# A change to a kernel

A Trainium2 kernel in Tile. Each change is traced through the code before it is run; then its result is given, and at the end why.

## The inputs

From the reference program:

~~~python
D_MODEL = 1024
BATCH = 1
SEQ = 2048
DEPTH = 1
CHUNK = 64
QBLOCK = 128
HEAD_DIM = 64
MIX_WIDTH = D_MODEL
A_HEADS = 4
A_WIDTH = A_HEADS * 2 * HEAD_DIM
B_HEADS = 8
B_WIDTH = B_HEADS * HEAD_DIM
IN_WIDTH = 6 * 512
D_FF = ((8 * D_MODEL // 3 + 255) // 256) * 256
PLE_DIM = 256
ROPE_THETA = 10000.0
LN_EPS = 1e-5
DEEPNORM_ALPHA = (2.0 * DEPTH) ** 0.25
DEEPNORM_BETA = (8.0 * DEPTH) ** -0.25
kernel_name = "hymba_diff_stickbreak_deepnorm_encoder"
_first_inputs = setup_inputs
_narrow_inputs = setup_inputs
~~~

The reference program's inputs, by name, type and shape:

~~~text
x: float32 [1, 2048, 1024]
p: float32 [1, 1, 2048, 256]
ln_emb_g: float32 [1024]
ln_emb_b: float32 [1024]
w_in: float32 [1, 1024, 3072]
lam_q1: float32 [1, 64]
lam_k1: float32 [1, 64]
lam_q2: float32 [1, 64]
lam_k2: float32 [1, 64]
subln_g: float32 [1, 128]
w_out: float32 [1, 1024, 1024]
ln1_g: float32 [1, 1024]
ln1_b: float32 [1, 1024]
w_ffn_gate: float32 [1, 1024, 2816]
w_ffn_up: float32 [1, 1024, 2816]
w_ffn_down: float32 [1, 2816, 1024]
ln2_g: float32 [1, 1024]
ln2_b: float32 [1, 1024]
w_ple_gate: float32 [1, 1024, 1024]
b_ple_gate: float32 [1, 1024]
w_ple_proj: float32 [1, 256, 1024]
ln3_g: float32 [1, 1024]
ln3_b: float32 [1, 1024]
~~~

## The kernel

This version passes the check below. Parts that the changes do not touch are left out, as marked.

~~~python
import math
from contextlib import ExitStack
import numpy as np
import concourse.bass as bass
import concourse.tile as tile
from concourse import mybir
from concourse.masks import make_identity
F32 = mybir.dt.float32
F32R = mybir.dt.float32r
BF16 = mybir.dt.bfloat16
AF = mybir.ActivationFunctionType
ALU = mybir.AluOpType
AX = mybir.AxisListType
PSUM = bass.MemoryType.PSUM
DRAM = bass.MemoryType.DRAM
S = 2048
D = 1024
KT = D // 128
FF = 2816
NF = FF // 128
PLE = 256
TG = 512
NTG = S // TG
EPS = 1e-5
ALPHA = 2.0 ** 0.25
NEG = -1e30
# ... lines 27 to 33 stand in the diff
        self.sizes = dict((id(p), n) for p, n in pools)
        self.i = 0
    def tile(self, shape, dtype, name, tag):
        p = self.slots[self.i % len(self.slots)]
        self.i += 1
        return p.tile(shape, dtype, name=name, tag=tag, bufs=self.sizes[id(p)])
class Order:
    def __init__(self, tc):
        self.tc = tc
    def after(self, later, earlier):
        self.tc.add_manual_dep(later, earlier, mybir.DependencyInfo(
            mybir.DependencyClass.NoSync, mybir.DependencyReason.DATA), reason="Order")
    def traced(self, since):
        res = []
# ... lines 48 to 55 left out
class Pace(Order):
    def __init__(self, tc, share, slack):
        super().__init__(tc)
        self.share, self.slack = share, slack
        self.marks, self.end = [], 0.0
        self.at, self.n = 0.0, 0
    def lead(self, g):
# ... lines 63 to 69 stand in the diff
            new = self.traced(last)
            last = new[0].name if new else last
            while self.n < len(self.marks) - 1 and self.marks[self.n + 1][0] <= pos:
                self.n += 1
            if pos > 0:
# ... lines 75 to 92 stand in the diff
    nc = tc.nc
    vec, act, pe, pool, sync = nc.vector, nc.scalar, nc.tensor, nc.gpsimd, nc.sync
    def f(t):
        return t.bitcast(F32)
    def pools(es, side="left"):
        return lambda n, bufs, **kw: es.enter_context(
            tc.tile_pool(name=n, bufs=bufs, reuse_waits="tile", side=side, **kw))
    const = ctx.enter_context(tc.tile_pool(name="const", bufs=1))
    dram = ctx.enter_context(tc.tile_pool(name="scratch", bufs=1, space=DRAM))
    h0_d = dram.tile([S, D], F32, name="h0_d")
    qA_d = dram.tile([8, 2, 64, S], F32, name="qA_d")
    kA_d = dram.tile([8, 2, 64, S], F32, name="kA_d")
    qB_d = dram.tile([8, 2, 64, S], F32, name="qB_d")
    kB_d = dram.tile([8, 2, 64, S], F32, name="kB_d")
# ... lines 107 to 112 stand in the diff
    vec.tensor_copy(identb, ident)
    maskA = const.tile([128, 64], BF16, name="maskA")
# ... lines 115 to 126 left out
    scrap = const.tile([128, 1], F32, name="scrap")
    neglam = const.tile([128, 1], F32, name="neglam")
    gs2 = const.tile([128, 1], F32, name="gs2")
    with tc.tile_pool(name="lamp", bufs=1) as lp:
# ... lines 131 to 134 left out
        vec.tensor_tensor(out=pr, in0=lam[:, 0:4:2], in1=lam[:, 1:4:2], op=ALU.mult)
        sm = lp.tile([128, 2], F32, name="sm")
        vec.tensor_reduce(out=sm, in_=pr, axis=AX.X, op=ALU.add)
        ee = lp.tile([128, 2], F32, name="ee")
        act.activation(out=ee, in_=sm, func=AF.Exp)
        vec.tensor_tensor(out=neglam, in0=ee[:, 1:2], in1=ee[:, 0:1], op=ALU.subtract)
        vec.tensor_scalar(out=neglam, in0=neglam, scalar1=-LAM_INIT, scalar2=None, op0=ALU.add)
        gcol = lp.tile([128, 1], F32, name="gcol")
        sync.dma_start(out=gcol, in_=a["subln_g"])
        vec.tensor_scalar(out=gs2, in0=gcol, scalar1=(1.0 - LAM_INIT) * RS, scalar2=None, op0=ALU.mult)
    pl = pools(ctx)
    rp, wpa, hp0 = pl("raw", 3), pl("wa", 5), pl("hT", 8)
    acc, gu, att, avp = (pl(n, b, space=PSUM) for n, b in (("acc", 2), ("gu", 2), ("att", 3), ("avp", 1)))
    four = Ring((acc, 2), (gu, 2))
    tables = Tables(tc, scrap, epst)
    def bank(p, shape, name):
        return p.tile(shape, F32, name=name, tag="bank")
    def mm3(ps, lh, ll, rh, rl, first, last):
        pe.matmul(ps, lh, rh, start=first, stop=False)
        pe.matmul(ps, lh, rl, start=False, stop=False)
        pe.matmul(ps, ll, rh, start=False, stop=last)
    def split(src, hi, lo, lo_eng=None, scale=None):
        if scale is None:
            act.activation(out=hi, in_=src, func=AF.Copy)
            (lo_eng or vec).tensor_tensor(out=lo, in0=src, in1=f(hi), op=ALU.subtract)
        else:
            act.activation(out=hi, in_=src, func=AF.Copy, scale=scale)
            (lo_eng or vec).scalar_tensor_tensor(out=lo, in0=src, scalar=scale, in1=f(hi),
                                                 op0=ALU.mult, op1=ALU.subtract)
    def load_gb(gp, *names):
        res = []
        for name in names:
            row = []
            for i in range(2):
                t = gp.tile([128, 512], F32, name="gb", tag="gb")
                sync.dma_start(out=t, in_=a[name][:, 512 * i:512 * i + 512].to_broadcast([128, 512]))
                row.append(t)
            res.append(row)
        return res
    hs = [slice(0, 512), slice(512, 1024)]
    def layer_norm(sp, src, dst, g, b):
        st = sp.tile([128, 2, 6], F32, name="st", tag="st")
        for j in range(2):
            vec.bn_stats(out=st[:, j], in_=src[:, hs[j]])
        mv = sp.tile([128, 2], F32, name="mv", tag="mv")
        vec.bn_aggr(out=mv, in_=st)
        rstd = sp.tile([128, 2], F32, name="rstd", tag="rstd")
        pool.tensor_tensor(out=rstd[:, 1:2], in0=mv[:, 1:2], in1=epst, op=ALU.add)
        pool.tensor_tensor(out=rstd[:, 0:1], in0=rstd[:, 1:2], in1=mhalf[:, 0:1], op=ALU.pow)
        for j in range(2):
            vec.scalar_tensor_tensor(out=src[:, hs[j]], in0=src[:, hs[j]], scalar=mv[:, 0:1], in1=g[j],
                                     op0=ALU.subtract, op1=ALU.mult)
# ... lines 187 to 194 stand in the diff
                pe.transpose(ps[:, 128 * j:128 * j + 128], src_tiles[j][:, 128 * k:128 * k + 128], ident)
# ... lines 196 to 202 stand in the diff
        sync.dma_start(out=raw, in_=src)
        w = wp.tile([128, 2] + n, F32R, name="w", tag=tag)
        split(raw, w[:, 0], w[:, 1], lo_eng=pool)
        return w
# ... lines 207 to 212 stand in the diff
            s = min(st, key=lambda s: s[3] + (1 - s[3]) * s[2] / s[1])
            try:
                cost = next(s[0])
                s[2] += cost
# ... lines 217 to 290 stand in the diff
        es_, ls = {}, {}
        for m in (1, 0):
            qt = kp.tile([128, 2, QG], F32R, name="qt", tag="qt", bufs=4)
            for r in range(2):
                sync.dma_start(out=f(qt[64 * r:64 * r + 64]),
# ... lines 296 to 303 stand in the diff
                sync.dma_start(out=f(kt), in_=kA_d[2 * h + m, :, :, k0:k0 + 512].rearrange("s d t -> (s d) t"))
# ... lines 305 to 311 stand in the diff
                    if diag:
                        pe.matmul(ps[:, w - 64:w], identb, maskA, start=False, stop=True)
                    e0 = k0 % 1024
                    vec.tensor_scalar(out=es_[m, t][k0 // 1024][:, e0:e0 + w], in0=ps[:, :w], scalar1=-1.0,
                                      scalar2=mx[t][:, i - 1:i] if i else 3.0e38, op0=ALU.mult, op1=ALU.min,
                                      accum_out=mx[t][:, i:i + 1])
                    yield w * 2 / 2400
            for t in range(2):
# ... lines 320 to 326 stand in the diff
                    l = l[:, 2:3]
                ls[m, t] = l[:, 0:1]
        l0s = sp.tile([128, 2], F32, name="l0s", tag="l0s")
        for t in range(2):
            r = sp.tile([128, 1], F32, name="r", tag="r")
            vec.reciprocal(out=r, in_=ls[1, t])
            vec.scalar_tensor_tensor(out=r, in0=ls[0, t], scalar=neglam, in1=r, op0=ALU.mult, op1=ALU.mult)
            vec.tensor_scalar(out=l0s[:, t:t + 1], in0=ls[0, t], scalar1=RS, scalar2=None, op0=ALU.mult)
            for i, (e0, e1) in enumerate(zip(es_[0, t], es_[1, t])):
                ks = slice(0, min(nk[t] - 1024 * i, 1024))
# ... lines 337 to 349 stand in the diff
                    if i + u <= q0 // 128 + j:
                        k = i + u
                        pe.transpose(ps[:, u, 128 * j:128 * j + 128],
                                     ws[j][k // 8][:, 128 * (k % 8):128 * (k % 8) + 128], ident)
# ... lines 354 to 361 left out
        for i in range(0, last + 1, 2):
# ... lines 363 to 368 left out
            for u in range(2):
                c0 = 128 if i + u == last else 0
                mm3(av[:, c0:], vt[:, (i + u) % 4, 0], vt[:, (i + u) % 4, 1],
                    wt[:, 0, u, c0:], wt[:, 1, u, c0:], i + u == 0, i + u == last)
            yield 1.07 if i + 2 <= last else 0.64
        y = sp.tile([128, QG], F32, name="y", tag="y", bufs=2)
        act.activation(out=y, in_=av, func=AF.Copy)
# ... lines 376 to 383 stand in the diff
        vec.scalar_tensor_tensor(out=le, in0=l0s, scalar=EPS, in1=l0s, op0=ALU.mult, op1=ALU.mult)
        den = sp.tile([128, 2], F32, name="den", tag="den", bufs=2)
        vec.scalar_tensor_tensor(out=den, in0=ss, scalar=1.0 / 128.0, in1=le, op0=ALU.mult, op1=ALU.add)
# ... lines 387 to 402 stand in the diff
            if sub == 0 and u == 0:
                if c == tg:
                    qt = kp.tile([128, 2, TG], F32R, name="qt", tag="qt", bufs=2)
# ... lines 406 to 417 left out
            if u == 0:
                st[blk] = [], vt
# ... lines 420 to 426 stand in the diff
                pe.matmul(ps[:, w - 128:w], identb, maskB, start=False, stop=True)
            om = oms[rot[0] % len(oms)]
# ... lines 429 to 436 stand in the diff
            if c:
                vec.tensor_copy(out=cy[:, t:t + 1], in_=pr[:, 0:1])
            pool.tensor_tensor(out=be[:, :w], in0=be[:, :w], in1=pr[:, 1:w + 1], op=ALU.mult)
            st[blk][0].append(be)
            return w * 2 / 2400
# ... lines 442 to 448 stand in the diff
                for j in range(u if cut else 0, 2):
                    i = 2 * p + u
                    pe.transpose(pt[:, u, 128 * j:128 * j + 128], ws[j][:, 128 * i:128 * i + 128], ident)
            if cut:
                split(pt[:, 0], wt[:, 0, 0], wt[:, 1, 0])
# ... lines 454 to 457 left out
        def sums(blk, p, wt, cut):
            h, c, sub = blk
# ... lines 460 to 463 left out
            for u in range(2):
                i = 2 * p + u
                c0 = 128 if cut and u else 0
# ... lines 467 to 472 left out
        def finish(h):
# ... lines 474 to 478 left out
            r0 = 64 * (h % 2)
            sync.dma_start(out=mix_d[4 + h // 2, r0:r0 + 64, q0:q0 + TG], in_=mo)
        steps = [(blk, p) for blk in blocks for p in range(pairs(blk))]
        after = dict(zip(blocks, blocks[1:]))
# ... lines 483 to 487 left out
        for n, (blk, p) in enumerate(steps):
            first, last = p == 0, p == pairs(blk) - 1
# ... lines 490 to 500 left out
    def b_pools(es, name):
        pl = pools(es, "right")
        kp, ep, wp, sp, op, cp = (pl(name + n, b) for n, b in
                                  (("k", 2), ("e", 1), ("w", 2), ("s", 3), ("o", 1), ("c", 1)))
        oms = []
        for i in range(2):
# ... lines 507 to 577 stand in the diff
                    split(raw, t[:, 0], t[:, 1], lo_eng=pool)
                    ts.append(t)
                return lambda k, j, s: ts[k][:, s, 128 * j:128 * j + 128]
            def turn_rows(src, ts):
# ... lines 582 to 607 left out
            def done(g):
# ... lines 609 to 618 left out
            def load_h0(tg):
                ht = []
                for j in range(4):
                    t = tk.tile([128, D], F32, name="tok", tag="tok")
                    r0 = tg * TG + 128 * j
# ... lines 624 to 626 left out
            def out_proj(ht, x):
                for fh in range(2):
                    wide(x, "w_out", fh, lambda j, ps: add_to(ht[j][:, hs[fh]], ps, True))
            def normed(ht, name, then):
                g, b = load_gb(gp, name + "_g", name + "_b")
                for j in range(4):
                    layer_norm(sp, ht[j], ht[j], g, b)
# ... lines 634 to 641 stand in the diff
                    for kh in range(2):
                        raw = w1.tile([128, 4, 128], F32, name="w1r", tag="w1r", bufs=2)
                        sync.dma_start(out=raw, in_=a[name][m, :, 4 * kh:4 * kh + 4])
                        w = w1.tile([128, 2, 4, 128], F32R, name="w1", tag="w1")
                        split(raw, w[:, 0], w[:, 1], lo_eng=pool)
                        for k in range(4):
                            kk = 4 * kh + k
                            mm3(ps, w[:, 0, k], w[:, 1, k], hT[kk][:, 0], hT[kk][:, 1], kk == 0, kk == KT - 1)
# ... lines 650 to 673 stand in the diff
                    if m1 < NF:
                        for fh in range(2):
                            ws = [w_tile("w_ffn_down", m, fh) for m in range(m0, m1)]
                            for j in range(4):
                                yield from down(ws, fh, j)
                    else:
                        ws = [[w_tile("w_ffn_down", m, fh) for m in range(m0, m1)] for fh in range(2)]
                        for j in range(4):
                            for fh in range(2):
                                yield from down(ws[fh], fh, j)
            def load_p(tg, tp, tag):
                ts = []
                for k in range(2):
# ... lines 687 to 693 stand in the diff
                r0 = tg * TG + 128 * j
# ... lines 695 to 703 stand in the diff
                for fh in range(2):
                    gt = [fp.tile([128, 2, 512], F32, name="gt", tag="ft") for _ in range(2)]
                    gs = [gt[j // 2][:, j % 2] for j in range(4)]
                    wide(x, "w_ple_gate", fh, lambda j, ps: gate(gs[j], bg[fh], ps))
                    ws = [w_tile("w_ple_proj", k, fh) for k in range(2)]
# ... lines 709 to 711 left out
            def last(tg, h2, px, gx):
                h2T = []
                es_ = [tk.tile([128, D], F32, name="e", tag="tok") for _ in range(4)]
                for fh in range(2):
                    ws = [w_tile("w_ple_proj", k, fh) for k in range(2)]
# ... lines 717 to 720 left out
                ws = [[w_tile("w_ple_gate", k, fh) for k in range(KT)] for fh in range(2)]
                def gates(j):
                    gt = fp.tile([128, D], F32, name="gt", tag="ft")
                    for fh in range(2):
                        gate(gt[:, hs[fh]], bg[fh], done(summed(rows(h2T), ws[fh], j)))
                        gated(h2[j][:, hs[fh]], gt[:, hs[fh]], es_[j][:, hs[fh]])
                g, b = load_gb(gp, "ln3_g", "ln3_b")
                for j in range(4):
# ... lines 729 to 794 stand in the diff
def layout(inputs):
    i = {k: np.asarray(v) for k, v in inputs.items()}
    o = {"x": i["x"][0], "pT": i["p"][0, 0].T}
    for n in ("ln_emb_g", "ln_emb_b"):
        o[n] = i[n].reshape(1, D)
# ... lines 800 to 804 left out
    parts = []
# ... lines 806 to 813 left out
    o["cos"] = np.tile(np.cos(ang), (4, 1))
    o["sin"] = np.tile(np.sin(ang), (4, 1))
# ... lines 816 to 834 left out
~~~

## The check

Each version is built for the chip and then run in the instruction-level simulator with its race detector on. The run must end, and the outputs must be finite and agree with the reference within bounds. A version can fail by a data race, a semaphore race, a deadlock, NaN or inf, wrong values, a read of memory that it has not written, or a refusal by the build. The simulator fills memory that was never written with NaN and refuses most reads of bytes that still belong to an earlier tile. Tile gives a tile its slot at its first write; tiles of one tag take their slots in the order in which the code first writes them, while other ready work may be reordered; a deadlock over slots is found when the kernel is built. The race detector takes semaphore waits and drains, with what follows from them, as order. Queue order serves between TensorE's matmuls and transposes, except in the row-tile case below; on another engine it does not order a compute instruction's write after an earlier compute instruction's read, whatever the distance. It also counts as data races, when nothing orders them, two engines on one PSUM bank and 32-partition quadrant, reads included; two matmuls from different row tiles of one tiling mode into one bank and quadrant; and two Pool instructions in which different Q7 cores both read or both write the same 16 partitions, the cores being counted from each operand's start partition. A wait on an engine's compute instruction covers its earlier compute instructions. Most reads of SBUF or PSUM bytes last written under another tensor's name are refused, padding included.

## Change 1, to the kernel above

~~~diff
--- before.py
+++ after.py
@@ -27,7 +27,10 @@
 LAM_INIT = 0.8 - 0.6 * math.exp(-0.3 * 0)
 RS = 2.0 ** -11
 PE = mybir.EngineType.PE
-SH0, SL0, SWITCH, PA, PB = 0.5,60,[12,12],[(.4,10),(.6,10)],[(.3,6),(.5,6),(.3,6)]
+FIRST = ((0.8, 3.0), 3, (("b", 0, (0, 8)), ("a", 0, (0, 4)), ("a", 1, (0, 4)), ("b", 1, (0, 0))))
+LEADS = [((0.5, 3.0), (("b", 1, (0, 8)), ("a", 2, (0, 4)))),
+         ((0.5, 3.0), (("b", 2, (0, 8)), ("a", 3, (0, 2)))),
+         ((0.5, 3.0), (("a", 3, (2, 4)), ("b", 3, (0, 8))))]
 class Ring:
     def __init__(self, *pools):
         self.slots = [p for p, n in pools for _ in range(n)]
@@ -63,7 +66,7 @@
         for c in g:
             self.end += c
             self.marks.append((self.end, self.last()))
-    def fill(self, g):
+    def fill(self, g, until=None):
         last = self.last()
         for c in g:
             pos = self.share * (self.at - self.slack)
@@ -75,18 +78,21 @@
                 for i in new:
                     self.after(i, self.marks[self.n][1])
             self.at += c
+            if until and until():
+                break
 class Tables(Order):
     def __init__(self, tc, scrap, src):
         super().__init__(tc)
         self.scrap, self.src = scrap, src
-        self.gate, self.ops = None, []
-    def switch(self, func):
-        g = self.tc.nc.scalar.activation(out=self.scrap, in_=self.src, func=func).ins
-        for i in self.ops:
-            self.after(g, i)
-        self.gate, self.ops = g.name, []
-    def run(self, **kw):
-        i = self.tc.nc.scalar.activation(**kw).ins
+        self.func, self.gate, self.ops = None, None, []
+    def run(self, func, **kw):
+        act = self.tc.nc.scalar
+        if func != self.func:
+            g = act.activation(out=self.scrap, in_=self.src, func=func).ins
+            for i in self.ops:
+                self.after(g, i)
+            self.func, self.gate, self.ops = func, g.name, []
+        i = act.activation(func=func, **kw).ins
         self.after(i, self.gate)
         self.ops.append(i.name)
 def trunk(tc, ctx, a, out):
@@ -107,6 +113,7 @@
     vA_d = dram.tile([S, 4, 2, 128], F32, name="vA_d")
     vB_d = dram.tile([S, 8, 2, 64], F32, name="vB_d")
     mix_d = dram.tile([KT, 128, S], F32, name="mix_d")
+    hT_d = dram.tile([NTG - 1, KT, 128, 2, TG], F32, name="hT_d")
     ident = const.tile([128, 128], F32, name="ident")
     make_identity(nc, ident)
     identb = const.tile([128, 128], BF16, name="identb")
@@ -187,8 +194,7 @@
         for j in range(2):
             vec.scalar_tensor_tensor(out=dst[:, hs[j]], in0=src[:, hs[j]], scalar=rstd[:, 0:1], in1=b[j],
                                      op0=ALU.mult, op1=ALU.add)
-    def to_T(hp, src_tiles):
-        res = []
+    def to_T(hp, src_tiles, res):
         for k in range(KT):
             ps = bank(att, [128, TG], "ps")
             for j in range(4):
@@ -196,7 +202,7 @@
             t = hp.tile([128, 2, TG], F32R, name="hT", tag="hT")
             split(ps, t[:, 0], t[:, 1])
             res.append(t)
-        return res
+            yield 0.44
     def load_w(wp, src, tag="w"):
         n = list(src.shape[1:])
         raw = rp.tile([128] + n, F32, name="raw", tag="raw")
@@ -207,6 +213,8 @@
     def drain(g):
         for _ in g:
             pass
+    def merge(*streams):
+        drain(merged(*streams))
     def merged(*streams):
         st = [[x[0], float(x[1]), 0.0, x[2] if len(x) > 2 else 0.0] for x in streams]
         while st:
@@ -217,74 +225,133 @@
                 yield cost
             except StopIteration:
                 st.remove(s)
-    def w_cols(wp, c, i):
-        c0 = 512 * c + 256 * i
-        ws = [load_w(wp, a["w_in"][256 * k:256 * k + 256, c0:c0 + 256].rearrange("(r p) c -> p r c", p=128))
+    def w_cols(wp, w0, n, tag="w"):
+        if n == 512:
+            return [load_w(wp, a["w_in"][128 * k:128 * k + 128, w0:w0 + n], tag) for k in range(KT)]
+        ws = [load_w(wp, a["w_in"][256 * k:256 * k + 256, w0:w0 + n].rearrange("(r p) c -> p r c", p=128), tag)
               for k in range(KT // 2)]
         return [w[:, :, r] for w in ws for r in range(2)]
-    def project(c, i, hT, tg, ws, op, cs):
+    def project(c, hT, tg, wp, op, pp, js=None, ws=None):
         c0 = tg * TG
-        def columns(m0):
-            ps = bank(four, [128, TG], "pj")
-            for k in range(KT):
-                mm3(ps, ws[k][:, 0, m0:m0 + 128], ws[k][:, 1, m0:m0 + 128], hT[k][:, 0], hT[k][:, 1],
-                    k == 0, k == KT - 1)
-                yield 0.65
-            return ps
         if c in (0, 1):
+            cs = op.tile([128, 2, TG], F32, name="cs", tag="cs", bufs=1)
+            sync.dma_start(out=cs[:, 0], in_=a["cos"][:, c0:c0 + TG])
+            sync.dma_start(out=cs[:, 1], in_=a["sin"][:, c0:c0 + TG])
             dst = qA_d if c == 0 else kA_d
-            ps = []
-            for hf in range(2):
-                ps.append((yield from columns(128 * hf)))
-            t = [op.tile([128, 2, TG], F32, name=f"rt{n}", tag="hl") for n in range(2)]
-            for n in range(2):
-                vec.tensor_tensor(out=t[n][:, 0], in0=ps[n], in1=cs[:, n], op=ALU.mult)
-                vec.tensor_tensor(out=t[1 - n][:, 1], in0=ps[n], in1=cs[:, 1 - n], op=ALU.mult)
-            pool.tensor_tensor(out=t[0][:, 0], in0=t[0][:, 0], in1=t[1][:, 0], op=ALU.subtract)
-            pool.tensor_tensor(out=t[0][:, 1], in0=t[0][:, 1], in1=t[1][:, 1], op=ALU.add)
-            for hf in range(2):
-                hl = op.tile([128, 2, TG], F32R, name="hl", tag="hl")
-                split(t[0][:, hf], hl[:, 0], hl[:, 1], scale=0.125 if c == 0 else None)
-                for s in range(2):
-                    sync.dma_start(out=dst[4 * i:4 * i + 4, s, 32 * hf:32 * hf + 32, c0:c0 + TG], in_=f(hl[:, s]))
-        elif c in (3, 4):
+            for j in js:
+                ws = ws or w_cols(wp, 512 * c + 256 * j, 256)
+                ps = []
+                for hf in range(2):
+                    p_ = bank(pp, [128, TG], "pj")
+                    m0 = 128 * hf
+                    for k in range(KT):
+                        mm3(p_, ws[k][:, 0, m0:m0 + 128], ws[k][:, 1, m0:m0 + 128],
+                            hT[k][:, 0], hT[k][:, 1], k == 0, k == KT - 1)
+                        yield 0.65
+                    ps.append(p_)
+                t = [op.tile([128, 2, TG], F32, name=f"rt{i}", tag="hl") for i in range(2)]
+                for i in range(2):
+                    vec.tensor_tensor(out=t[i][:, 0], in0=ps[i], in1=cs[:, i], op=ALU.mult)
+                    vec.tensor_tensor(out=t[1 - i][:, 1], in0=ps[i], in1=cs[:, 1 - i], op=ALU.mult)
+                pool.tensor_tensor(out=t[0][:, 0], in0=t[0][:, 0], in1=t[1][:, 0], op=ALU.subtract)
+                pool.tensor_tensor(out=t[0][:, 1], in0=t[0][:, 1], in1=t[1][:, 1], op=ALU.add)
+                for hf in range(2):
+                    hl = op.tile([128, 2, TG], F32R, name="hl", tag="hl")
+                    split(t[0][:, hf], hl[:, 0], hl[:, 1], scale=0.125 if c == 0 else None)
+                    for s in range(2):
+                        sync.dma_start(out=dst[4 * j:4 * j + 4, s, 32 * hf:32 * hf + 32, c0:c0 + TG],
+                                       in_=f(hl[:, s]))
+            return
+        if c in (3, 4):
             dst = qB_d if c == 3 else kB_d
-            for m in range(2):
-                ps = yield from columns(128 * m)
-                hl = op.tile([128, 2, TG], F32R, name="hl", tag="hl")
-                split(ps, hl[:, 0], hl[:, 1], scale=0.125 if c == 3 else None)
-                h = 4 * i + 2 * m
-                for s in range(2):
-                    sync.dma_start(out=dst[h:h + 2, s, :, c0:c0 + TG], in_=f(hl[:, s]))
-        else:
-            nh, hd, dst = (2, 128, vA_d) if c == 2 else (4, 64, vB_d)
+            for j in range(2):
+                ws = w_cols(wp, 512 * c + 256 * j, 256)
+                for m in range(2 * j, 2 * j + 2):
+                    p_ = bank(pp, [128, TG], "pj")
+                    m0 = 128 * (m % 2)
+                    for k in range(KT):
+                        mm3(p_, ws[k][:, 0, m0:m0 + 128], ws[k][:, 1, m0:m0 + 128],
+                            hT[k][:, 0], hT[k][:, 1], k == 0, k == KT - 1)
+                        yield 0.65
+                    hl = op.tile([128, 2, TG], F32R, name="hl", tag="hl")
+                    split(p_, hl[:, 0], hl[:, 1], scale=0.125 if c == 3 else None)
+                    for s in range(2):
+                        sync.dma_start(out=dst[2 * m:2 * m + 2, s, :, c0:c0 + TG], in_=f(hl[:, s]))
+            return
+        nh, hd, dst, n = (4, 128, vA_d, 512) if c == 2 else (4, 64, vB_d, 256)
+        for i in range(512 // n):
+            if n == 256:
+                ws = w_cols(wp, 512 * c + n * i, n)
             for j in range(4):
-                ps = bank(four, [128, 256], "pj")
+                p_ = bank(pp, [128, n], "pj")
                 t0 = 128 * j
                 for k in range(KT):
-                    mm3(ps, hT[k][:, 0, t0:t0 + 128], hT[k][:, 1, t0:t0 + 128], ws[k][:, 0], ws[k][:, 1],
-                        k == 0, k == KT - 1)
-                    yield 0.325
+                    mm3(p_, hT[k][:, 0, t0:t0 + 128], hT[k][:, 1, t0:t0 + 128],
+                        ws[k][:, 0], ws[k][:, 1], k == 0, k == KT - 1)
+                    yield 0.65 * n / 512
                 hl = op.tile([128, nh, 2, hd], F32R, name="hl", tag="hl")
-                split(ps.rearrange("p (h e) -> p h e", h=nh), hl[:, :, 0], hl[:, :, 1])
-                sync.dma_start(out=dst[c0 + t0:c0 + t0 + 128, nh * i:nh * i + nh], in_=f(hl))
+                split(p_.rearrange("p (h e) -> p h e", h=nh), hl[:, :, 0], hl[:, :, 1])
+                sync.dma_start(out=dst[c0 + t0:c0 + t0 + 128, 4 * i:4 * i + 4], in_=f(hl))
+    def stage_embed(hp, op):
+        with ExitStack() as es:
+            pl = pools(es, "right")
+            hx, xp, sp, gp, w1, w4 = (pl(n, b) for n, b in (("e_h", 4), ("e_x", 4), ("e_s", 4), ("e_g", 4),
+                                                            ("e_w", 8), ("e_w4", 4)))
+            hp = Ring((hp, 8), (hx, 4))
+            gb = []
+            def embed(tg):
+                tiles = []
+                for j in range(4):
+                    r0 = tg * TG + j * 128
+                    ht = xp.tile([128, D], F32, name="ht", tag="ht")
+                    sync.dma_start(out=ht, in_=a["x"][r0:r0 + 128])
+                    if not gb:
+                        gb.extend(load_gb(gp, "ln_emb_g", "ln_emb_b"))
+                    layer_norm(sp, ht, ht, *gb)
+                    sync.dma_start(out=h0_d[r0:r0 + 128], in_=ht)
+                    tiles.append(ht)
+                return tiles
+            wres = {}
+            def chunks(tg, hT, cs):
+                for c in cs:
+                    if c not in wres:
+                        wres[c] = w_cols(w1 if c == 2 else w4, 512 * c, 512 if c == 2 else 256, f"w{c}")
+                    yield from project(c, hT, tg, None, op, four, (0,), wres[c])
+            def turn(tg, tiles, hT):
+                yield from to_T(hp, tiles, hT)
+                for k in range(KT):
+                    if tg:
+                        sync.dma_start(out=hT_d[tg - 1, k], in_=f(hT[k]))
+            hT = []
+            drain(turn(NTG - 1, embed(NTG - 1), hT))
+            for tg in range(NTG - 1, -1, -1):
+                if tg:
+                    tiles = embed(tg - 1)
+                drain(chunks(tg, hT, (0, 1)))
+                nxt = []
+                if tg:
+                    merge((chunks(tg, hT, (2,)), 20.8), (turn(tg - 1, tiles, nxt), 3.5))
+                    hT = nxt
+                else:
+                    drain(chunks(tg, hT, (2,)))
+            return hT
     QG = 256
-    def group_a(tg, kp, ep, e1p, wp, sp):
+    def group_a(tg, heads, kp, ep, e1p, wp, sp, sc, tp):
         pend = tail = nt = None
-        for h in range(4):
+        for h in range(*heads):
             for qg in (2 * tg, 2 * tg + 1):
                 box = []
-                gens = [(scores_a(h, qg, box, kp, ep, e1p, sp), 4 * (qg * 2 + 1.5) * 128 * 2 / 2400 + 0.2)]
+                gens = [(scores_a(h, qg, box, kp, ep, e1p, sp, sc), 4 * (qg * 2 + 1.5) * 128 * 2 / 2400 + 0.2)]
                 if pend:
                     gens.append(pend)
                 if tail:
-                    gens.append((tail_a(*tail, sp), 1.0, 0.05))
+                    gens.append((tail_a(*tail, sp, tp), 1.0, 0.05))
                 yield from merged(*gens)
                 tail, nt = nt, []
-                pend = (sums_a(h, qg, box, nt, kp, wp, sp), (qg + 1) * 1.07, 0.25)
-        yield from merged(pend, (tail_a(*tail, sp), 1.0, 0.05))
-        yield from tail_a(*nt, sp)
-    def scores_a(h, qg, box, kp, ep, e1p, sp):
+                pend = (sums_a(h, qg, box, nt, kp, wp, sp, tp), (qg + 1) * 1.07, 0.25)
+        yield from merged(pend, (tail_a(*tail, sp, tp), 1.0, 0.05))
+        yield from tail_a(*nt, sp, tp)
+    def scores_a(h, qg, box, kp, ep, e1p, sp, sc):
         q0 = qg * QG
         nk = [q0 + 128, q0 + 256]
         parts = range(0, nk[1], 512)
@@ -296,8 +363,7 @@
                                in_=qA_d[2 * h + m, :, :, q0:q0 + QG].rearrange("s d t -> d s t"))
             mx = []
             for t in range(2):
-                es_[m, t] = [(e1p if m else ep).tile([128, 1024], F32, name="e", tag="hT" if m else "e",
-                                                     bufs=4) for _ in range(0, nk[t], 1024)]
+                es_[m, t] = [(e1p if m else ep)() for _ in range(0, nk[t], 1024)]
                 mx.append(sp.tile([128, 4], F32, name="mx", tag="mx"))
             for i, k0 in enumerate(parts):
                 kt = kp.tile([128, 512], F32R, name="kt", tag="kt", bufs=4)
@@ -305,7 +371,7 @@
                 for t in range(2):
                     w = min(512, nk[t] - k0)
                     diag = k0 + w == nk[t]
-                    ps = bank(att, [128, 512], "ps")
+                    ps = bank(sc, [128, 512], "ps")
                     ks, qs = kt[:, :w], slice(128 * t, 128 * t + 128)
                     pe.matmul(ps[:, :w], qt[:, 0, qs], ks, start=True, stop=False)
                     pe.matmul(ps[:, :w], qt[:, 1, qs], ks, start=False, stop=not diag)
@@ -320,7 +386,7 @@
                 l = sp.tile([128, 3], F32, name="l", tag="l")
                 for i, e in enumerate(es_[m, t]):
                     e = e[:, :min(nk[t] - 1024 * i, 1024)]
-                    tables.run(out=e, in_=e, func=AF.Exp, scale=-1.0, bias=mx[t][:, len(parts) - 1:len(parts)],
+                    tables.run(AF.Exp, out=e, in_=e, scale=-1.0, bias=mx[t][:, len(parts) - 1:len(parts)],
                                accum_out=l[:, i:i + 1])
                 if len(es_[m, t]) > 1:
                     vec.tensor_tensor(out=l[:, 2:3], in0=l[:, 0:1], in1=l[:, 1:2], op=ALU.add)
@@ -337,13 +403,13 @@
                 vec.tensor_scalar(out=e1[:, ks], in0=e1[:, ks], scalar1=r, scalar2=None, op0=ALU.mult)
                 pool.tensor_tensor(out=e0[:, ks], in0=e0[:, ks], in1=e1[:, ks], op=ALU.add)
         box.extend((es_[0, 0], es_[0, 1], l0s))
-    def sums_a(h, qg, box, tail, kp, wp, sp):
+    def sums_a(h, qg, box, tail, kp, wp, sp, tp):
         q0 = qg * QG
         ws, l0s = box[:2], box[2]
         av = bank(avp, [128, QG], "av")
         last = q0 // 128 + 1
         def turned(i):
-            ps = bank(att, [128, 2, QG], "pt")
+            ps = bank(tp, [128, 2, QG], "pt")
             wt = wp.tile([128, 2, 2, QG], F32R, name="wt", tag="wt", bufs=2)
             for u in range(2):
                 for j in range(2):
@@ -376,8 +442,8 @@
         sq = sp.tile([128, QG], F32, name="sq", tag="sq", bufs=1)
         act.activation(out=sq, in_=av, func=AF.Square, scale=RS)
         tail.extend((h, q0, y, sq, l0s))
-    def tail_a(h, q0, y, sq, l0s, sp):
-        ss = bank(att, [128, 2], "ss")
+    def tail_a(h, q0, y, sq, l0s, sp, tp):
+        ss = bank(tp, [128, 2], "ss")
         for t in range(2):
             pe.matmul(ss[:, t:t + 1], sq[:, 128 * t:128 * t + 128], ones, start=True, stop=True)
         le = sp.tile([128, 2], F32, name="le", tag="le", bufs=2)
@@ -387,16 +453,16 @@
         rst = sp.tile([128, 2], F32, name="rst", tag="rst", bufs=2)
         pool.tensor_tensor(out=rst, in0=den, in1=mhalf[:, 0:2], op=ALU.pow)
         yield 0.5
-        rb = bank(att, [128, QG], "rb")
+        rb = bank(tp, [128, QG], "rb")
         for t in range(2):
             pe.transpose(rb[:, 128 * t:128 * t + 128], rst[:, t:t + 1].to_broadcast([128, 128]), ident)
         vec.scalar_tensor_tensor(out=y, in0=y, scalar=gs2, in1=rb, op0=ALU.mult, op1=ALU.mult)
         sync.dma_start(out=mix_d[h, :, q0:q0 + QG], in_=y)
         yield 0.4
     rot = [0]
-    def group_b(tg, ep, oms, sp, kp, wp, op):
+    def group_b(tg, heads, ep, oms, sp, kp, wp, op, sc, tp):
         q0 = tg * TG
-        blocks = [(h, c, sub) for h in range(8) for c in range(tg, -1, -1) for sub in range(2)]
+        blocks = [(h, c, sub) for h in range(*heads) for c in range(tg, -1, -1) for sub in range(2)]
         st = {}
         def scores(blk, u):
             h, c, sub = blk
@@ -420,7 +486,7 @@
             t = 2 * sub + u
             diag = c == tg
             w = 128 * (t + 1) if diag else 512
-            ps = bank(att, [128, 512], "ps")
+            ps = bank(sc, [128, 512], "ps")
             pe.matmul(ps[:, :w], qt[:, 0, 128 * t:128 * t + 128], kt[:, :w], start=True, stop=False)
             pe.matmul(ps[:, :w], qt[:, 1, 128 * t:128 * t + 128], kt[:, :w], start=False, stop=not diag)
             if diag:
@@ -429,8 +495,8 @@
             rot[0] += 1
             be = ep.tile([128, 512], F32, name="be", tag="be", bufs=6)
             pr = ep.tile([128, 513], F32, name="pr", tag="pr", bufs=2)
-            tables.run(out=om[:, 512 - w:512], in_=ps[:, :w], func=AF.Sigmoid, scale=-1.0)
-            tables.run(out=be[:, :w], in_=ps[:, :w], func=AF.Sigmoid)
+            tables.run(AF.Sigmoid, out=om[:, 512 - w:512], in_=ps[:, :w], scale=-1.0)
+            tables.run(AF.Sigmoid, out=be[:, :w], in_=ps[:, :w])
             rev = om[:, 512:511 - w if w < 512 else None:-1]
             vec.tensor_tensor_scan(out=pr[:, w::-1], data0=rev, data1=rev,
                                    initial=1.0 if diag else cy[:, t:t + 1], op0=ALU.mult, op1=ALU.bypass)
@@ -442,7 +508,7 @@
         def turned(blk, p):
             h, c, sub = blk
             ws, vt = st[blk]
-            pt = bank(att, [128, 2, 256], "pt")
+            pt = bank(tp, [128, 2, 256], "pt")
             wt = wp.tile([128, 2, 2, 256], F32R, name="wt", tag="wt")
             cut = c == tg and p == sub
             for u in range(2):
@@ -507,71 +573,25 @@
             om = cp.tile([128, 513], F32, name=f"om{i}")
             pool.memset(om[:, 512:513], 1.0)
             oms.append(om)
-        return lambda tg: group_b(tg, ep, oms, sp, kp, wp, op)
-    def a_pools(es, name):
+        return lambda tg, heads, sc, tp: group_b(tg, heads, ep, oms, sp, kp, wp, op, sc, tp)
+    def a_pools(es, name, *more):
         pl = pools(es, "right")
         kp, ep, wp, sp = pl(name + "k", 2), pl(name + "e", 4), pl(name + "w", 2), pl(name + "s", 6)
-        return lambda tg, e1p: group_a(tg, kp, ep, e1p, wp, sp)
-    def first(attend):
-        with ExitStack() as es, ExitStack() as xs:
-            pl = pools(es)
-            hx, wb, op, cp = pl("p_h", 8), pl("p_w", 5), pl("p_o", 5), pl("p_c", 2)
-            plx = pools(xs, "right")
-            xp, gp, sp = plx("x_t", 6), plx("x_g", 4), plx("x_s", 4)
-            hp, wp = Ring((hp0, 8), (hx, 8)), Ring((wpa, 5), (wb, 5))
-            gb = []
-            def embed(tg):
-                tiles = []
-                for j in range(4):
-                    r0 = tg * TG + j * 128
-                    ht = xp.tile([128, D], F32, name="ht", tag="ht")
-                    sync.dma_start(out=ht, in_=a["x"][r0:r0 + 128])
-                    if not gb:
-                        gb.extend(load_gb(gp, "ln_emb_g", "ln_emb_b"))
-                    layer_norm(sp, ht, ht, *gb)
-                    sync.dma_start(out=h0_d[r0:r0 + 128], in_=ht)
-                    tiles.append(ht)
-                return tiles
-            def tables_of(tg):
-                cs = cp.tile([128, 2, TG], F32, name="cs", tag="cs")
-                for n, name in enumerate(("cos", "sin")):
-                    sync.dma_start(out=cs[:, n], in_=a[name][:, tg * TG:tg * TG + TG])
-                return cs
-            units = [(c, i) for c in (2, 0, 1, 3, 4, 5) for i in range(2)]
-            def passes(tgs, hTs, ahead):
-                cs = [None, None]
-                queue, held = [], {}
-                for n, u in enumerate(units):
-                    queue.append((u, 0))
-                    if n + 1 >= ahead:
-                        queue.extend((v, 1) for v in units[:ahead] if n + 1 == ahead)
-                        if n + 1 > ahead:
-                            queue.append((u, 1))
-                for u, g in queue:
-                    if g == 0:
-                        held[u] = w_cols(wp, *u)
-                    if u[0] == 0 and cs[g] is None:
-                        cs[g] = tables_of(tgs[g])
-                    if hTs[g] is None:
-                        hTs[g] = to_T(hp, second[0])
-                    yield from project(*u, hTs[g], tgs[g], held[u], op, cs[g])
-            tiles = embed(0)
-            second = [embed(1)]
-            drain(passes((0, 1), [to_T(hp, tiles), None], 2))
-            tiles = embed(2)
-            second = [embed(3)]
-            hTs = [to_T(hp, tiles), to_T(hp, second[0])]
-            xs.close()
-            attend(passes((2, 3), hTs, 1))
-    def dense(group_of_a, aes):
+        n = [0]
+        def e0():
+            n[0] += 1
+            p, tag = ((ep, "e"), more[0])[n[0] % 2]
+            return p.tile([128, 1024], F32, name="e0", tag=tag)
+        def e1():
+            return more[1][0].tile([128, 1024], F32, name="e1", tag=more[1][1])
+        return lambda tg, heads, sc, tp: group_a(tg, heads, kp, e0, e1, wp, sp, sc, tp)
+    def dense(mid, rest, late):
         with ExitStack() as es:
-            pl = pools(es)
+            pl = pools(es, "right")
             hx, tk, gp, sp = pl("d_h", 4), pl("d_t", 8), pl("d_g", 4), pl("d_s", 4)
-            fp, w1, op = pl("d_f", 4), pl("d_w1", 4), pl("d_o", 2)
             wps, accs = [Ring((wpa, 5))], [acc]
-            def load_mix(tg):
-                ts = []
-                for k in range(KT):
+            def load_mix(tg, ts, ks=range(KT)):
+                for k in ks:
                     raw = rp.tile([128, TG], F32, name="mraw", tag="raw")
                     sync.dma_start(out=raw, in_=mix_d[k, :, tg * TG:tg * TG + TG])
                     t = (hx if k < 4 else hp0).tile([128, 2, TG], F32R, name="mT", tag="hT")
@@ -634,8 +654,10 @@
                     then(j)
             def norm1(h1):
                 normed(h1, "ln1", lambda j: None)
-                return to_T(hp0, h1)
-            def gate_up(m, hT, with_exp):
+                hT = []
+                drain(to_T(hp0, h1, hT))
+                return hT
+            def gate_up(m, hT):
                 pss = []
                 for name in ("w_ffn_gate", "w_ffn_up"):
                     ps = bank(gu, [128, TG], "gu")
@@ -650,24 +672,19 @@
                             yield 0.65
                     pss.append(ps)
                 sg = op.tile([128, TG], F32, name="sg", tag="sg")
-                if with_exp:
-                    tables.run(out=sg, in_=pss[0], func=AF.Exp, scale=-1.0)
-                    vec.tensor_scalar(out=sg, in0=sg, scalar1=1.0, scalar2=None, op0=ALU.add)
-                    vec.reciprocal(out=sg, in_=sg)
-                else:
-                    tables.run(out=sg, in_=pss[0], func=AF.Sigmoid)
-                vec.tensor_tensor(out=sg, in0=sg, in1=pss[0], op=ALU.mult)
-                vec.tensor_tensor(out=sg, in0=sg, in1=pss[1], op=ALU.mult)
+                act.activation(out=sg, in_=pss[0], func=AF.Tanh, scale=0.5)
+                vec.scalar_tensor_tensor(out=sg, in0=sg, scalar=1.0, in1=pss[0], op0=ALU.add, op1=ALU.mult)
+                vec.scalar_tensor_tensor(out=sg, in0=sg, scalar=0.5, in1=pss[1], op0=ALU.mult, op1=ALU.mult)
                 ft = fp.tile([128, 2, TG], F32R, name="ft", tag="ft")
                 split(sg, ft[:, 0], ft[:, 1])
                 return ft
-            def ffn(h1, hT, cuts, with_exp=False):
+            def ffn(h1, hT, cuts):
                 fts = {}
                 end = cuts[-1]
                 for m0, m1 in zip(cuts, cuts[1:]):
                     for m in range(m0, min(m1 + 1, end)):
                         if m not in fts:
-                            fts[m] = yield from gate_up(m, hT, with_exp)
+                            fts[m] = yield from gate_up(m, hT)
                     def down(ws, fh, j):
                         ps = yield from summed(lambda i, j, s: fts[m0 + i][:, s, 128 * j:128 * j + 128], ws, j)
                         add_to(h1[j][:, hs[fh]], ps, m0 == 0)
@@ -687,7 +704,7 @@
                     raw = rp.tile([128, TG], F32, name="praw", tag="raw")
                     sync.dma_start(out=raw, in_=a["pT"][128 * k:128 * k + 128, tg * TG:tg * TG + TG])
                     t = tp.tile([128, 2, TG], F32R, name="pT", tag=tag)
-                    split(raw, t[:, 0], t[:, 1], lo_eng=pool)
+                    split(raw, t[:, 0], t[:, 1], scale=0.5)
                     ts.append(t)
                 return lambda k, j, s: ts[k][:, s, 128 * j:128 * j + 128]
             def store(tg, ht, j):
@@ -695,9 +712,9 @@
                 sync.dma_start(out=out[r0:r0 + 128], in_=ht[j])
             def gate(g, bias, ps):
                 vec.tensor_tensor(out=g, in0=bias, in1=ps, op=ALU.add)
-                tables.run(out=g, in_=g, func=AF.Sigmoid)
+                act.activation(out=g, in_=g, func=AF.Tanh, scale=0.5)
             def gated(h, g, e):
-                vec.tensor_tensor(out=g, in0=g, in1=e, op=ALU.mult)
+                vec.scalar_tensor_tensor(out=g, in0=g, scalar=1.0, in1=e, op0=ALU.add, op1=ALU.mult)
                 add_to(h, g, True)
             def ple(tg, h2, x, px):
                 bg, = load_gb(gp, "b_ple_gate")
@@ -729,66 +746,108 @@
                     gates(j)
                     layer_norm(sp, h2[j], h2[j], g, b)
                     store(tg, h2, j)
+            ts = []
+            load_mix(0, ts, range(4))
+            drain(mid)
+            x = load_mix(0, ts, range(4, KT))
             h1 = load_h0(0)
-            out_proj(h1, load_mix(0))
-            hT = norm1(h1)
-            bes, group_of_b = ExitStack(), None
+            out_proj(h1, x)
+            normed(h1, "ln1", lambda j: None)
+            drain(rest)
+            late.close()
+            pl = pools(es)
+            fp, w1, op = pl("d_f", 4), pl("d_w1", 4), pl("d_o", 2)
+            hT = []
+            drain(to_T(hp0, h1, hT))
+            def parts(items):
+                kind, kes = None, ExitStack()
+                for g, tg, heads in items:
+                    if g != kind:
+                        kes.close()
+                        kes, kind = ExitStack(), g
+                        use = a_pools(kes, "da", (tk, "tok"), (hx, "hT")) if g == "a" else b_pools(kes, "db")
+                    yield from use(tg, heads, att, att)
+                kes.close()
             for tg in range(NTG):
-                if tg < 2:
-                    m = SWITCH[tg]
-                    if tg:
-                        tables.switch(AF.Exp)
-                        aes = ExitStack()
-                        group_of_a = a_pools(aes, "a3")
-                    pace = Pace(tc, *PA[tg])
-                    pace.lead(group_of_a(tg + 2, hx))
-                    pace.fill(ffn(h1, hT, range(0, m + 1, 3), True))
-                    aes.close()
-                    tables.switch(AF.Sigmoid)
-                    group_of_b = b_pools(bes, f"b{tg + 1}")
-                    pace = Pace(tc, *PB[tg])
-                    pace.lead(group_of_b(tg + 1))
-                    pace.fill(ffn(h1, hT, list(range(m, NF - 2, 3)) + [20, NF]))
-                    if tg == 0:
-                        bes.close()
-                elif tg == 2:
-                    pace = Pace(tc, *PB[tg])
-                    pace.lead(group_of_b(tg + 1))
-                    pace.fill(ffn(h1, hT, list(range(0, NF - 2, 3)) + [20, NF]))
-                    bes.close()
+                if tg + 1 < NTG:
+                    pace = Pace(tc, *LEADS[tg][0])
+                    pace.lead(parts(LEADS[tg][1]))
+                    pace.fill(ffn(h1, hT, (0, 3, 6, 9, 12, 15, 18, 20, NF)))
+                else:
                     gx = pools(es, "right")("d_gx", 2)
-                else:
                     wps[0] = Ring((wpa, 5), (pools(es, "right")("d_wx", 11), 11))
                     accs[0] = Ring((acc, 2), (att, 3))
                     px = load_p(tg, hx, "hT")
-                    drain(ffn(h1, hT, list(range(0, NF - 3, 3)) + [NF]))
+                    drain(ffn(h1, hT, (0, 3, 6, 9, 12, 15, 18, NF)))
                     last(tg, h1, px, gx)
                     break
                 h2, h2T = h1, []
-                x = load_mix(tg + 1)
+                x = load_mix(tg + 1, [])
                 h1 = load_h0(tg + 1)
                 normed(h2, "ln2", lambda j: turn_rows(h2[j], h2T))
                 out_proj(h1, x)
                 px = load_p(tg, fp, "ft")
                 hT = norm1(h1)
                 ple(tg, h2, rows(h2T), px)
-    with ExitStack() as right:
-        aes = ExitStack()
-        attention = {}
-        def attend(rest):
-            pace = Pace(tc, SH0, SL0)
-            with ExitStack() as bes:
-                tables.switch(AF.Sigmoid)
-                pace.lead(b_pools(bes, "b0")(0))
-            tables.switch(AF.Exp)
-            attention["a"] = a_pools(aes, "a")
-            with ExitStack() as es:
-                e1p = pools(es, "right")("a_f", 4)
-                for tg in range(2):
-                    pace.lead(attention["a"](tg, e1p))
-            pace.fill(rest)
-        first(attend)
-        dense(attention["a"], aes)
+    late = ExitStack()
+    pl = pools(late)
+    wpb, op = pl("wb", 2), pl("p_o", 4)
+    wp = Ring((wpa, 5), (wpb, 2))
+    hT = stage_embed(hp0, op)
+    def load_hT(tg):
+        res = []
+        for k in range(KT):
+            t = hp0.tile([128, 2, TG], F32R, name="hTq", tag="hT")
+            sync.dma_start(out=f(t), in_=hT_d[tg - 1, k])
+            res.append(t)
+        return res
+    def filler(tg, cs, pp, hT=None):
+        hT = hT or load_hT(tg)
+        for c in cs:
+            yield from project(c, hT, tg, wp, op, pp, (1,))
+    drain(filler(0, (3, 4, 5, 0, 1), four, hT))
+    units = [(tg, c) for tg in range(1, NTG) for c in ((0, 1), (3,), (4,), (5,))]
+    def fill(items, pp, done):
+        hT = {}
+        for tg, cs in items:
+            if tg not in hT:
+                hT = {tg: load_hT(tg)}
+            yield from filler(tg, cs, pp, hT[tg])
+            done.append((tg, cs))
+    (share, slack), held, leads = FIRST
+    pace, done = Pace(tc, share, slack), []
+    filled = fill(units[:len(units) - held], acc, done)
+    def once(*us):
+        pace.fill(filled, lambda: all(u in done for u in us))
+    def lead_a(use, tg, heads, h0, h1):
+        h0, h1 = max(h0, heads[0]), min(h1, heads[1])
+        if h0 < h1:
+            pace.lead(use(tg, (h0, h1), att, gu))
+    kind, kes = None, ExitStack()
+    for g, tg, heads in leads:
+        if heads[0] == heads[1]:
+            continue
+        if g != kind:
+            kes.close()
+            kes, kind = ExitStack(), g
+            if g == "a":
+                ex = pools(kes, "right")("a_x", 4)
+                use = a_pools(kes, "a", (ex, "e0"), (ex, "e1"))
+            else:
+                use = b_pools(kes, "b")
+        if g == "a":
+            lead_a(use, tg, heads, 0, 2)
+            if tg:
+                once((tg, (0, 1)))
+            lead_a(use, tg, heads, 2, 4)
+        else:
+            if tg:
+                once((tg, (3,)), (tg, (4,)), (tg, (5,)))
+            pace.lead(use(tg, heads, att, gu))
+    pace.fill(filled)
+    kes.close()
+    rest = fill(units[len(units) - held:], acc, done)
+    dense(iter(()), rest, late)
 _ORDER = ["x", "pT", "ln_emb_g", "ln_emb_b", "w_in", "cos", "sin", "lam_q1", "lam_k1", "lam_q2", "lam_k2",
           "subln_g", "w_out", "ln1_g", "ln1_b", "w_ffn_gate", "w_ffn_up", "w_ffn_down", "ln2_g", "ln2_b",
           "w_ple_gate", "b_ple_gate", "w_ple_proj", "ln3_g", "ln3_b"]
~~~

### Trace

1. Hunks in order.
- Constants: `FIRST`, `LEADS` replace the old shares; `Pace.fill` gains `until`.
- `Tables.run` switches on a change of `func`, writing `scrap`.
- New DRAM tile `hT_d` [3, 8, 128, 2, 512].
- `to_T` becomes a generator; `w_cols` gains a 512-wide form.
- `project` takes `wp`, `pp`, `js`, `ws`; tag "cs" with bufs=1.
- `stage_embed`: resident weights w0, w1, w2; `hp = Ring((hp, 8), (hx, 4))`, tag "hT".
- Attention groups take head ranges and banks `sc`, `tp`; `a_pools` borrows tags for e0, e1.
- `dense`: right side; SiLU and gate through Tanh; `load_p` scales by 0.5; `late` pools.
- Main: `load_hT`, `filler`, `fill`, leads.

2. Which slots hold the hT tiles in `stage_embed`? The ring list is hp0 ×8, then hx ×4, index mod 12.
- tg3: i=0..7, all hp0.
- tg2: i=8..11 hx, 12..15 hp0. hp0 is full until chunk 2 of tg3 ends; `merge` traces these among its matmuls, but chunk 2 uses banks of `four` and needs no hT slot. The transposes of k=4..7 use att (3 banks): k=4,5,6 fill them while their splits wait for hp0. The k=7 transpose is then not ready. Slot-blocked work can be passed by other ready work, so chunk 2 finishes and frees hp0.
- tg1: i=16..19 hp0 (four free), 20..23 hx, which wait for tg2's chunks in the same way.
- tg0: i=24..31, all hp0. Four free, four wait on tg1.
The returned `hT` therefore lies wholly in hp0, which outlives the stack; no tile of the closed `e_h` is read later.

3. Resident weights. w0 and w1 share pool `e_w4` under separate tags, 4 tiles each (`KT // 2`), bufs 4. w2 has 8 tiles in `e_w`, bufs 8. Each tile is [128,2,2,256] or [128,2,512] F32R, 4 KiB. Counts match exactly, so nobody waits for a slot.

4. SBUF in `stage_embed`, KiB per partition. Left: raw 3×2=6 (raw [128,2,256] or [128,512] fp32), wa 20, hT 32, wb 8, p_o hl 16 + cs 4: 86. Right: e_h 16, e_x 16, e_g 8, e_w 32, e_w4 32, e_s small: about 104. Sum about 190 plus constants, against about 208 by the Trainium skill, SBUF — State Buffer. It fits with margin.

5. SBUF in `dense` with A attention, the tightest place. Left after `late.close()`: 58 + d_f 16 + d_w1 (w1 4×4, w1r 2×2 = 20) + d_o 4 = 98. Right: d_h 16, d_t 32, d_g 8, d_s small = 56. `da` pools: e 16, qt 4×2=8, kt 4×2=8, wt 2×4=8, y 2, sq 1, vt [128,4,2,128] 4 KiB at an unprinted bufs. The old version held these same dense pools and `a_pools` together, with e at bufs=4; the new e0 and e1 borrow existing tags. Growth is nil; the total cannot be closed because vt's line is left out. Before `late.close()`: 86 + 56, far under.

6. Projection coverage. `stage_embed` does c=0,1 with j=0 and c=2 for all tg. For c=2, n=512, one i, `dst[..., 0:4]` covers all four vA heads, with bank [128,512]. `filler(0, (3,4,5,0,1), ...)` does tg0 with js=(1,); `ws` starts None, so columns `512*c+256` load. For c=5, i=0,1 write vB heads 0:4 and 4:8. The units cover tg1..3; 12 units, `held`=3, so `rest` holds (3,(3,)), (3,(4,)), (3,(5,)), and `filled` the other nine, including (3,(0,1)).

7. Is every DRAM read traced after its write?
- b0 reads q, k, v of tg0, after the drain.
- a0, qg=0,1: `parts` = range(0,512,512) at most, k columns 0:512, written.
- a1 heads 0,1 read `qA_d[2h+m]`, indices 0..3, the j=0 half written in `stage_embed` for every tg; k columns up to 1024. Heads 2,3 come after `once((1,(0,1)))`; `done.append` runs on the `next` after the last yield, which also traces the final DMAs, and the loop breaks one yield into the next unit. Ordered.
- ("b",1,(0,0)) is skipped; `pace.fill(filled)` drains the rest.
- a qg even loads `kt` k0:k0+512; for qg=4, k0=1024 reaches 1536, inside tg2, written.
- `load_mix(0)` follows a0 and b0. `LEADS[0]` gives b1, a2 before `load_mix(1)`; `LEADS[1]` gives b2 before `load_mix(2)`; a3 heads 0,1 then 2,3 and b3 precede `load_mix(3)`. b3 follows `drain(rest)`.
- `hT_d[tg-1]` is written for tg=3,2,1 and read for the same; the load goes into `f(t)`, fp32 to fp32 on sync, no cast.

8. hp0 in `dense`. `filled`'s tg3 tiles (8 slots) are released after their last matmul. Then `load_mix(0, ts, range(4, KT))` takes four; `out_proj` releases them. `rest` is a new `fill` and reloads tg3, eight slots, first written in code order after the mix tiles. `to_T(hp0, h1, hT)` waits for `rest`. `x = load_mix(...)` returns the lambda over `ts`, now eight long. No cycle.

9. Borrowed e slots in `dense`. For qg=7, nk=[1920,2048]: two e tiles per (m,t). e1: four live in hx "hT", bufs 4; hx is free during ffn, as `load_mix(tg+1)` is traced later. e0 alternates: four per scores, two in "e", two in "tok"; with the pending sums, four and four. tok holds h1 (4) plus 4 = 8. Exactly fits. In the first stage `a_x` gives tags e0 and e1 4 slots each, at most one tile per (m,t) since nk ≤ 1024.

10. Pace edges. Filler instructions follow lead marks with `marks[n+1][0] <= pos`. Can a lead wait on a filler that waits on it? In the first `once`, marks cover only b0, a0, a1 heads 0,1, none of which reads filler output or uses acc, wp or op: leads use att, gu, avp. a1 heads 2,3 read only filler work traced before their marks exist. In `dense`, ffn uses gu and acc while leads use att and avp; e0 tok slots do not depend on ffn. Tables gates chain only attention activations in trace order, since the Tanh calls bypass `tables.run`. No cycle is visible.

11. Values. `(tanh(x/2)+1)*x` then `*0.5*up` equals silu(x)·up. For the gate, `(tanh+1)*e` with p scaled by 0.5 equals sigmoid·e. Each `scalar_tensor_tensor` in `gate_up` has one PSUM input; the Trainium skill, PSUM — Partial Sum Buffer, allows one. In `gated`, `e` is either PSUM or SBUF with `g` in SBUF. The scaled `split` in `load_p` passes no `lo_eng`, so it runs on vec. The one "cs" slot is read by vec only, and its reload is ordered by Tile's release.

12. PSUM. `tp`=gu in the first stage: `ss`, `rb` and `pt` share two banks, each released without needing a later one. `group_a` with two heads has four (h,qg) trips, so `tail` is filled at the end.

13. Weighing. No fault follows from the printed lines. The riskiest new access is a1 heads 2,3 reading `qA_d`/`kA_d` indices 4..7, closed by `once((tg, (0, 1)))`. Residual risks are a slot deadlock in the exactly full tok and hT tags, and SBUF space in `dense`. The forecast is a pass.

Verdict before the run: it passes the check (chance of passing: 66 in 100).

### Result

The version passed the check.

## Why change 1 passed

A near version produced NaN or inf:

~~~text
NonfiniteError: qA_d_61 has 32768 nan elements, 100%
~~~

From that version to this one (the hunks that bear on the fault; 2 others are left out):

~~~diff
--- before.py
+++ after.py
@@ -67,5 +67,5 @@
             self.end += c
             self.marks.append((self.end, self.last()))
-    def fill(self, g):
+    def fill(self, g, until=None):
         last = self.last()
         for c in g:
@@ -79,4 +79,6 @@
                     self.after(i, self.marks[self.n][1])
             self.at += c
+            if until and until():
+                break
 class Tables(Order):
     def __init__(self, tc, scrap, src):
@@ -812,18 +814,38 @@
                 hT = {tg: load_hT(tg)}
             yield from filler(tg, cs, pp, hT[tg])
+            done.append((tg, cs))
     (share, slack), held, leads = FIRST
-    pace = Pace(tc, share, slack)
-    tps = Ring((gu, 2))
+    pace, done = Pace(tc, share, slack), []
+    filled = fill(units[:len(units) - held], acc, done)
+    def once(*us):
+        pace.fill(filled, lambda: all(u in done for u in us))
+    def lead_a(use, tg, heads, h0, h1):
+        h0, h1 = max(h0, heads[0]), min(h1, heads[1])
+        if h0 < h1:
+            pace.lead(use(tg, (h0, h1), att, gu))
+    kind, kes = None, ExitStack()
     for g, tg, heads in leads:
-        pass
-    with ExitStack() as bes:
-        pace.lead(b_pools(bes, "b0")(0, (0, 8), att, gu))
-    with ExitStack() as aes:
-        ex = pools(aes, "right")("a_x", 4)
-        use = a_pools(aes, "a", (ex, "e0"), (ex, "e1"))
-        for g, tg, heads in leads[1:]:
+        if heads[0] == heads[1]:
+            continue
+        if g != kind:
+            kes.close()
+            kes, kind = ExitStack(), g
+            if g == "a":
+                ex = pools(kes, "right")("a_x", 4)
+                use = a_pools(kes, "a", (ex, "e0"), (ex, "e1"))
+            else:
+                use = b_pools(kes, "b")
+        if g == "a":
+            lead_a(use, tg, heads, 0, 2)
+            if tg:
+                once((tg, (0, 1)))
+            lead_a(use, tg, heads, 2, 4)
+        else:
+            if tg:
+                once((tg, (3,)), (tg, (4,)), (tg, (5,)))
             pace.lead(use(tg, heads, att, gu))
-        pace.fill(fill(units[:len(units) - held], acc))
-    rest = fill(units[len(units) - held:], acc)
+    pace.fill(filled)
+    kes.close()
+    rest = fill(units[len(units) - held:], acc, done)
     dense(iter(()), rest, late)
 _ORDER = ["x", "pT", "ln_emb_g", "ln_emb_b", "w_in", "cos", "sin", "lam_q1", "lam_k1", "lam_q2", "lam_k2",
~~~

The easiest place to break was the read of `qA_d` by A attention for tg=1, heads 2 and 3. `stage_embed` projects chunks 0 and 1 only with `(0,)`, so `dst[4 * j:4 * j + 4, ...]` fills indices 0..3. Indices 4..7 of tg=1 come later, from unit `(1, (0, 1))`, whose `filler` passes `(1,)`. Heads 2,3 read `qA_d[2 * h + m]`, indices 4..7.

The rule comes from how Tile traces code: dependencies follow the traced access history, so a read traced before its writer waits on nothing. Here `lead_a(use, tg, heads, 0, 2)`, then `once((tg, (0, 1)))`, then `lead_a(use, tg, heads, 2, 4)` traces the writes first; `done.append((tg, cs))` runs only after the unit's last `dma_start` is traced.

The near version (its `FIRST` is not printed) led each A group whole, with no split at head 2, through `for g, tg, heads in leads[1:]` and only afterwards called `pace.fill(fill(...))`. Its message, `qA_d_61 has 32768 nan elements, 100%`, fits one q load: 2 × 64 × 256 = 32768 elements, all unwritten. The message names no head; the first such load is likely head 2, m=1, index 5, columns 512:768. What a chip would read there is not run.

The trace in hindsight. Step 7 decided it: it split a1 into heads 0,1 (indices 0..3, written in `stage_embed`) and heads 2,3 behind `once((1,(0,1)))`, the line the near version lacked. Step 9 holds at nk=[1920,2048]: a scores call takes four e0 tiles there, two in "e" and two in "tok", so the counts four and four and 4 + 4 = 8 stand; Step 5 rested on vt's left-out line, step 11 on the unprinted `e` in `ple`. The build settles the open doubts: the full "tok" and "hT" tags give no slot deadlock, and `dense` fits in SBUF.

To carry over. When a projection is split into units traced among its consumers through generators, list for each DRAM read the index range and columns it takes, and find the line that forces the writing unit to be traced to its last DMA before that read is traced.
